# A change to a kernel

A Trainium2 kernel in raw Bass. Each change is traced through the code before it is run; then its result is given, and at the end why.

## The inputs

From the reference program:

~~~python
D_MODEL = 1024
BATCH = 1
SEQ = 256
DEPTH = 2
D_MIX = D_MODEL
D_CONV = D_MIX // 4
D_POOL = D_MIX // 4
D_ATTN = D_MIX // 2
N_HEADS = 4
HEAD_DIM = D_ATTN // (2 * N_HEADS)
V_DIM = 2 * HEAD_DIM
CONV_WIDTH = 31
POOL_WINDOWS = (2, 4, 8, 16)
N_POOL_GROUPS = len(POOL_WINDOWS)
POOL_GROUP_DIM = D_POOL // N_POOL_GROUPS
D_FF = 256 * ((8 * D_MODEL // 3 + 255) // 256)
D_IN = 2 * D_CONV + D_POOL + 3 * D_ATTN
Q_BLOCK = 128
NORM_EPS = 1e-6
GRID_W = 64
CTX_LEN = 256
N_EVEN = (DEPTH + 1) // 2
N_ODD = DEPTH // 2
EPS = 1e-6
FOURIER_GROUPS = 4
FOURIER_GROUP_DIM = 128
FOURIER_WIDTH = FOURIER_GROUPS * FOURIER_GROUP_DIM
CONV_GROUPS = 4
CONV_WIDTH_2 = 512
CONV_K = 3
EVEN_IN = FOURIER_WIDTH + 3 * CONV_WIDTH_2
EVEN_OUT = FOURIER_WIDTH + CONV_WIDTH_2
N_HEADS_2 = 16
N_KV_HEADS = 4
GQA_GROUP = N_HEADS_2 // N_KV_HEADS
HEAD_DIM_2 = 64
Q_DIM = N_HEADS_2 * HEAD_DIM_2
KV_DIM = N_KV_HEADS * HEAD_DIM_2
QKV_OUT = Q_DIM + 2 * KV_DIM
WINDOW = 128
ATT_BLOCK = 128
def setup_inputs(seed=0):
    out = dict(first_inputs(seed))
    for name, value in second_inputs(seed + 1).items():
        if name != "x":
            out[name + "_2"] = value
    return out
def setup_inputs(seed=0):
    import zlib
    import numpy as np
    out = dict(_drawn_inputs(seed))
    spreads = {}
    factors = {'ffn1_norm': 2.698,
     'conv_dw_bias': 2.738,
     'conv_ln_gain': 4.008,
     'conv_ln_bias': 4.471,
     'q_norm': 3.2,
     'k_norm': 3.308,
     'attn_subln': 3.243,
     'ffn2_norm': 3.976,
     'ctx_2': 2.675,
     'b_mod_2': 2.793,
     'norm_mix_g_2': 4.798,
     'norm_ffn_g_2': 12.941,
     'q_norm_g_2': 45.084,
     'k_norm_g_2': 51.369,
     'sink_logit_2': 8.0,
     'b_router_g_2': 34.945,
     'b_router_e_2': 50.732}
    for name, (base, spread) in spreads.items():
        noise = np.random.default_rng([zlib.crc32(name.encode()), seed]).standard_normal(out[name].shape)
        drawn = base * np.exp(spread * noise) if base else spread * noise
        out[name] = __import__('jax').numpy.asarray(drawn.astype(out[name].dtype))
    for name, factor in factors.items():
        out[name] = (out[name] * factor).astype(out[name].dtype)
    return out
~~~

## The kernel

This version passes the check below. Parts that the changes do not touch are left out, as marked.

~~~python
from contextlib import ExitStack
import concourse.bass as bass
import numpy as np
from concourse import mybir
ALU = mybir.AluOpType
ACT = mybir.ActivationFunctionType
X = mybir.AxisListType.X
F32 = mybir.dt.float32
F32R = mybir.dt.float32r
U32 = mybir.dt.uint32
I32 = mybir.dt.int32
P = 128
D = 1024
KD = D // P
SEQ = 256
DEPTH = 2
RAW = 4
RING = 12
SPLIT = 3
PC = 256
BANK = 512
AT = 2048
T_COLS = 4096 + 8 * 36
T_ROUTER = 4096
FF = 2816
MOD_COLS = 3072
MOD_Q = MOD_COLS // 4
FF_UNITS = FF // PC
EPS = 1e-6
HEADS = 4
HD = 64
CONV_W = 31
PAD = CONV_W // 2
TAP_STEPS = (CONV_W + 3) // 4
MIX_ORDER = (3, 4, 5, 6, 0, 1, 7, 8, 2)
ZW = SEQ + 4 * (TAP_STEPS - 1)
EXPERTS = 32
GROUPS = 4
PER_GROUP = EXPERTS // GROUPS
NLOG = GROUPS + EXPERTS
POOL_WINDOWS = (2, 4, 8, 16)
TILES = (4, 2)
BLK = 64
EXTRA = (16, 8)
BLOCKS = tuple(EXPERTS + e for e in EXTRA)
# ... lines 46 to 52 stand in the diff
    for l in range(DEPTH):
        stages += [(f"ffn{2 * l}", 3 * FF_UNITS), (f"in{l}", 9), (f"out{l}", 4), (f"ffn{2 * l + 1}", 3 * FF_UNITS)]
    stages += [("even", 8), ("even_out", 4), ("odd", 6), ("odd_out", 4), ("end", 0)]
    for name, n in stages:
        base[name] = g
        g += n
    return base
def const_table():
    cols, at = [], {}
    def put(name, a):
        a = np.asarray(a, np.float32).reshape(P, -1)
        at[name] = (sum(c.shape[1] for c in cols), a.shape[1])
        cols.append(a)
    i = np.arange(P)
    put("ident", np.eye(P))
    put("tri", i[:, None] < i[None, :])
    put("iota", np.broadcast_to(i, (P, P)))
    put("tokid", i[:, None] + P * (np.arange(8) % 4)[None, :] - 4 * BANK)
    w = 2 * np.pi * (np.outer(i, i) % P) / P
    put("dft_c", np.cos(w))
    put("dft_ns", -np.sin(w))
    t = np.arange(SEQ)
    freq = (np.float32(10000.0) ** (-np.arange(16, dtype=np.float32) / np.float32(16))).astype(np.float32)
    pos = np.stack([t // 64, t % 64], -1).astype(np.float32)
    ang = (pos[:, :, None] * freq).astype(np.float32).astype(np.float64)
    for name, f in (("cos", np.cos), ("sin", np.sin)):
        put(name, f(ang).reshape(2, P, 32).transpose(1, 0, 2))
    at["resident"] = (0, sum(c.shape[1] for c in cols))
# ... lines 81 to 93 left out
def build(nc, A, out):
    G0 = panel_plan()
# ... lines 96 to 100 left out
    R0, R1, R2, R3 = 0, 4096, 4096 + 3072, 4096 + 3072 + 3456
    with ExitStack() as ctx:
        def sb(name, shape, dt=F32):
            return ctx.enter_context(nc.sbuf_tensor(name, shape, dt))
        def sem(name):
            return ctx.enter_context(nc.semaphore(name))
        raw = sb("raw", [P, RAW, KD * PC])
        with nc.sbuf_tensor("expert_ahead", [P, 2 * SPLIT, KD * PC], F32) as ahead:
            pass
        w_hi = sb("w_hi", [P, SPLIT, KD * PC], F32R)
        w_lo = sb("w_lo", [P, SPLIT, KD * PC], F32R)
# ... lines 112 to 120 left out
        W = sb("work", [P, R3 + 6144])
        late_own = sb("expert_late", [P, 2, KD * PC])
# ... lines 123 to 151 left out
        def w(a, n):
            return W[:, a:a + n]
        ident, tri, iota = k("ident"), k("tri"), k("iota")
        hrow = w(R0, 4096).rearrange("p (t d) -> p t d", t=4)
        def gain(n):
            return w(R3 + 1024 if n < 7 else R1 + 1024 if n == 7 else R1 + 2048, D)
        def affine_rows(j):
            return w(R3 + j * BANK, BANK)
# ... lines 160 to 178 left out
        tapw = [w(a, 1024).rearrange("p (q j m) -> p q j m", q=4, j=TAP_STEPS) for a in (R2 + 2048, R3)]
# ... lines 180 to 186 left out
        kn = w(R3, 1024)
        qT = w(R0, 1024).rearrange("p (h n) -> p h n", h=4)
        kT = w(R0 + 1024, 1024).rearrange("p (h n) -> p h n", h=4)
        ndist = w(R3 + 2048, 512).rearrange("p (t n) -> p t n", t=2)
        band = xres[:, 2:4, :].rearrange("p a b -> p (a b)").rearrange("p (t g n) -> p t g n", t=2, g=4)
        rows1 = w(R3 + 2560, 1024).rearrange("p (l n) -> p l n", l=2)
        pool_bd = w(R3 + 3584, 512).rearrange("p (l c n) -> p l c n", l=2, c=2)
        v1 = w(R3 + 4096, 1024).rearrange("p (t n) -> p t n", t=2)
        s1 = w(R3 + 5120, 1024).rearrange("p (b n) -> p b n", b=2)
# ... lines 196 to 199 left out
        on = w(R2 + 1536, 512)
# ... lines 201 to 205 left out
        def mod_sum(f, s, q):
            if f < 3:
                return (w(R0 + 2048 + q * MOD_Q, MOD_Q) if q < 2 else w(R3 + 4096 + (q - 2) * MOD_Q, MOD_Q)) if s == 0 else \
                    (w(R3, MOD_Q), w(R1 + 1024, MOD_Q), once[:, 0, 3072:3072 + MOD_Q], once[:, 1, 3072:3072 + MOD_Q])[q]
            return w(R3 + 2560 + q * MOD_Q, MOD_Q) if q < 2 else once[:, q - 2, 3072:3072 + MOD_Q]
# ... lines 211 to 213 left out
        sc_rows = w(R3, 2048).rearrange("p (s d) -> p s d", s=2)
        sh_rows = w(R3 + 2048, 2048).rearrange("p (s d) -> p s d", s=2)
        g_rows = w(R3 + 4096, 2048).rearrange("p (s d) -> p s d", s=2)
# ... lines 217 to 219 left out
        bT = w(R3, 2048).rearrange("p (j n) -> p j n", j=4)
        cT = w(R3 + 2048, 2048).rearrange("p (j n) -> p j n", j=4)
# ... lines 222 to 227 left out
        kT2 = w(R3, 2048).rearrange("p (h n) -> p h n", h=4)
        v2 = w(R3 + 2048, 1024).rearrange("p (t n) -> p t n", t=4)
        mask = w(R3 + 3072, 1024).rearrange("p (t n) -> p t n", t=2)
        rope_a = w(R3, 1024)
        rope_b = w(R3 + 1024, 1024)
# ... lines 233 to 241 left out
        xT = w(R3 + 5120, 1024).rearrange("p (b n) -> p b n", b=2)
# ... lines 243 to 248 left out
        half_g = w(R3 + 4096, 2 * BANK).rearrange("p (s n) -> p s n", s=2)
# ... lines 250 to 276 left out
        r_turned = r(3328, 4, EXPERTS)
        r_turn = w(R1, 8).rearrange("p (k t) -> p k t", k=2)
        r_xs = r(1376, EXPERTS)
        r_shift = r(1408, EXPERTS)
        r_ex = r(1440, 16, EXPERTS)
        r_ex2 = r(1952, 16, EXPERTS)
        r_exid = r(2464, 16)
        r_s = r(2480, 16, 4)
        r_sl = r(2544, 2, 4)
        r_sli = r(2552, 2, 4).bitcast(I32)
        r_blki = r(2560, 2, 4).bitcast(I32)
        r_ini = r(2568, 2, 4).bitcast(I32)
        r_blkf = r(2576, 2, 4)
        r_inf = r(2584, 2, 4)
        r_more = r(2592, EXPERTS, 7)
        r_blk = r(2816, 8, 64)
        r_is_blk = r(1952, 8, 48)
        r_pos = w(R2 + 2576, 8).rearrange("p (k t) -> p k t", k=2)
        r_main_onehot = r(1440, 8, BLK)
        first_xg = w(R1 + 2048, 1024)
        r_first = w(R1 + 1040, 8 * BLK).rearrange("p (t e n) -> p t e n", t=4, e=2)
        r_onehot = r(256, 8, BLK)
        landed = [sem(f"raw_landed_{i}") for i in range(RAW)]
        mod_landed = [sem(f"mod_half_panel_landed_{i}") for i in range(2)]
        mod_free = [sem(f"mod_half_slot_free_{i}") for i in range(2)]
# ... lines 302 to 311 stand in the diff
        x_landed = sem("x_landed")
        ctx_landed = sem("context_rows_landed")
        ctx_norm_landed = sem("context_norm_rows_landed")
        ctx_gate_landed = sem("context_gate_rows_landed")
        const_landed = sem("const_landed")
        cond_landed = sem("cond_landed")
        bmod_landed = sem("bmod_landed")
        ones_ready = sem("ones_ready")
        cond_zero = sem("cond_cleared")
        ident_landed = sem("resident_consts_landed")
        cond_ready = sem("cond_ready")
        mod_copied = sem("mod_copied")
        mod_stored = sem("mod_stored")
        gain_landed = sem("gain_landed")
        modb_landed = sem("mod_rows_landed")
        gate_landed = sem("gate_rows_landed")
        ms_ready = sem("mean_square_ready")
        sums_ready = sem("square_sums_ready")
        out_tile_done = sem("first_out_tile_done")
        x_part_ready = sem("residual_part_ready")
        rows_ready = sem("router_rows_ready")
        std_ready = sem("std_ready")
        row_ready = sem("row_ready")
        half_row_ready = sem("half_row_ready")
        tr_ready = sem("transposed_ready")
# ... lines 337 to 417 left out
        ex_landed = [sem(f"extra_raw_landed_{m}") for m in range(DEPTH)]
        ex_gathered = [sem(f"extra_gathered_{m}") for m in range(DEPTH)]
        ex_pe = [sem(f"extra_pe_steps_{m}") for m in range(DEPTH)]
        ex_act = [sem(f"extra_act_steps_{m}") for m in range(DEPTH)]
        ex_dve = [sem(f"extra_dve_steps_{m}") for m in range(DEPTH)]
        combined = sem("tile_combined")
        out_stored = sem("out_stored")
        NORMS = [2, 2, 2, 0, 2, 2, 2, 0, 4, 4, 4, 2]
        TILE0 = [sum(NORMS[:n]) for n in range(13)]
        BANK0 = [2 * t for t in TILE0]
        gain_src = {3: A["post_norm"][0], 7: A["post_norm"][1]}
        for l in range(DEPTH):
            gain_src[8 + 2 * l], gain_src[9 + 2 * l] = A["norm_mix_g_2"][l], A["norm_ffn_g_2"][l]
        MODB = [16 * c for c in (1, 12, 12, 16)]
        X_TILE = {0: (1, 2), 1: (4, 6), 2: (8, 9), 3: (11, 13)}
        X_POST = {4: (5, 7), 8: (12, 14)}
        X_COLUMNS = {2: 3, 6: 10, 9: 15, 11: 20}
        STEP = {0: 1, 1: 2, 2: 3, 4: 4, 5: 5, 6: 6, (8, 1): 7, (8, 0): 8, 9: 9, (10, 0): 10, (10, 1): 11, 11: 12}
        GATE = [16 * c for c in (0, 4, 5, 7)]
        PE_STEPS, DVE_STEPS = (6, 5), (4, 2)
        def slot(p):
            return w_hi[:, p % SPLIT, :], w_lo[:, p % SPLIT, :]
        def raw_slot(p):
            return raw[:, p % RAW, :], landed[p % RAW], 16 * (p // RAW + 1)
        MAIN = 6 * EXPERTS
# ... lines 443 to 452 stand in the diff
            if j < 2:
# ... lines 454 to 472 stand in the diff
            return [v.rearrange("p (k n) -> p k n", k=2) for v in pair]
        def T(a, n):
            return t_hi[:, a:a + n], t_lo[:, a:a + n]
        CONST_DMAS = 9
        block = ctx.enter_context(nc.Block())
        @block.sync
# ... lines 479 to 485 stand in the diff
                sp.dma_start(dst.rearrange("p (k n) -> p k n", k=2 if down else KD), src).then_inc(landed_in, 16)
            def cols(wt, c0):
                return wt.rearrange("(k p) n -> p k n", p=P)[:, :, bass.ds(c0, PC)]
            def rows(wt, k0):
                return wt.rearrange("(k p) n -> p k n", p=P)[:, bass.ds(k0, 2), :]
            sp.dma_start(xres[:, 0:2, :], A["x"][0].rearrange("(t p) d -> p t d", p=P)).then_inc(x_landed, 16)
            def mod_load(f, kk, half):
                l, c0 = divmod(f * MOD_COLS, 6 * D)
                a = half * MOD_COLS // 2
                sp.wait_ge(mod_free[half], KD * f + kk + 1)
                sp.dma_start(mod_raw[:, a:a + MOD_COLS // 2],
                             A["w_mod_2"][l][bass.ds(kk * P, P), c0 + a:c0 + a + MOD_COLS // 2]).then_inc(mod_landed[half], 16)
            def ffn(f, wg, wu, wd):
                p0 = G0[f"ffn{f}"]
                def gate(u, j):
                    load(p0 + 3 * u - 1, p0 + j, cols(wg, u * PC))
                def up(u, j):
                    load(p0 + 3 * u, p0 + j + 1, cols(wu, u * PC))
                def down(u, j):
                    load(p0 + 3 * u + 1, p0 + j + 2, rows(wd, u * 2 - 2), True)
                load(p0, p0, cols(wg, 0))
                load(p0 + 1, p0 + 1, cols(wu, 0))
                gate(1, 2)
                up(1, 2)
                down(1, 2)
                if f % 2:
                    sp.wait_ge(x_ready, 2 * f)
                mod_load(f, 0, 0)
                with sp.Fori(0, 2) as i:
# ... lines 515 to 526 left out
                    mod_load(f, 3 * i + 2, 0)
                    down(u + 2, 11)
                    mod_load(f, 3 * i + 2, 1)
                    gate(u + 3, 14)
                    up(u + 3, 14)
                    mod_load(f, 3 * i + 3, 0)
                    down(u + 3, 14)
                gate(10, 29)
                mod_load(f, 6, 1)
                up(10, 29)
                mod_load(f, 7, 0)
                down(10, 29)
                load(p0 + 32, p0 + 32, rows(wd, 20), True)
                mod_load(f, 7, 1)
            def panels(name, wt, starts):
                for j, c0 in enumerate(starts):
                    p = G0[name] + j
                    load(p, p, cols(wt, c0))
            for l in range(DEPTH):
                ffn(2 * l, A["ffn1_w_gate"][l], A["ffn1_w_up"][l], A["ffn1_w_down"][l])
                panels(f"in{l}", A["w_in"][l], [PC * c for c in MIX_ORDER])
                panels(f"out{l}", A["w_out"][l], range(0, 4 * PC, PC))
                ffn(2 * l + 1, A["ffn2_w_gate"][l], A["ffn2_w_up"][l], A["ffn2_w_down"][l])
            def moe(m):
                w1, w3 = (A[n][m].rearrange("e (p k) n -> p e (k n)", k=KD) for n in ("w1_2", "w3_2"))
# ... lines 552 to 613 stand in the diff
                                     part((w1, w3)[j % 2], e, j // 2)).then_inc(ex_landed[m], 16)
                    for h in range(2):
                        sp.dma_start(extra_raw(m, 4 + h).rearrange("p (a n) -> p a n", a=1),
                                     part(w2, e, h)).then_inc(ex_landed[m], 16)
                sp.wait_ge(extra_ready, m + 1)
                used = sp.value_load(extra_used[0:1, m:m + 1], min_val=0, max_val=EXTRA[m])
                with sp.If(used > 0):
                    sp.wait_ge(expert_done, MAIN * (m + 1) - 2)
                    extra_loads(sp.value_load(extra_id[0:1, 0:1], min_val=0, max_val=EXPERTS - 1))
                    with sp.Fori(1, EXTRA[m]) as i:
                        e = sp.value_load(extra_id[0:1, bass.ds(i, 1)], min_val=0, max_val=EXPERTS - 1)
                        sp.wait_ge(ex_pe[m], PE_STEPS[m] * i - (PE_STEPS[m] - 4))
                        extra_loads(e)
                    sp.wait_ge(ex_pe[m], PE_STEPS[m] * EXTRA[m])
                    sp.drain()
                with sp.Else():
                    sp.drain()
            panels("even", A["w_in_even_2"][0], range(0, 8 * PC, PC))
            panels("even_out", A["w_out_even_2"][0], range(0, 4 * PC, PC))
            moe(0)
            panels("odd", A["w_qkv_2"][0], range(0, 6 * PC, PC))
            panels("odd_out", A["w_o_2"][0], range(0, 4 * PC, PC))
            moe(1)
        @block.tensor
        def _(pe):
# ... lines 639 to 642 left out
            def at(pair, *idx):
                return [v[idx] for v in pair]
# ... lines 645 to 661 left out
            def rows_product(p, lhs, nt, out_at):
                pe.wait_ge(w_ready, p + 1)
# ... lines 664 to 671 left out
            def ffn(f, n):
                p0 = G0[f"ffn{f}"]
                def gate_up(u, j, par):
                    for half in range(2):
                        p = p0 + (3 * u - 1 if j else 0) + half
                        pe.wait_ge(w_ready, p + 1)
                        wt = hi3(slot(p0 + j + half))
                        for c in range(2):
                            for kk in range(KD):
                                if isinstance(u, int) and u == 0 and half == 0 and c == 0:
                                    hT_wait(n, kk)
                                mm = product(ps[:, 4 + 2 * par + c, half * PC:(half + 1) * PC],
# ... lines 684 to 686 left out
                def ffn_down(u, p, j, par, start=False):
                    pe.wait_ge(w_ready, p + 1)
# ... lines 689 to 707 left out
                pe.wait_ge(w_ready, p0 + 33)
# ... lines 709 to 725 left out
            def mix1(l):
                n = 4 * l + 1
                p = G0[f"in{l}"]
                po = G0[f"out{l}"]
# ... lines 730 to 737 left out
                def rows_panel(b, bank, half, wait_h=False):
                    pe.wait_ge(w_ready, p + b + 1)
# ... lines 740 to 742 left out
                def chan_panel(b, bank):
                    pe.wait_ge(w_ready, p + b + 1)
# ... lines 745 to 750 left out
                def turned(i, src):
                    pe.wait_ge(qkn_ready, 2 * l + i + 1)
                    for t in range(2):
                        for h in range(4):
                            mm = pe.transpose(ps[:, 4 + 2 * i + t, h * P:(h + 1) * P],
                                              src[:, t * 512 + h * P:t * 512 + (h + 1) * P], ident)
                    mm.then_inc(qkt_ready, 1)
                def scores(i):
                    qt, h = divmod(i, 4)
# ... lines 760 to 772 left out
                def values(i):
                    qt, h = divmod(i, 4)
# ... lines 775 to 827 left out
                def out_part(q, t, kks, first=False, last=False):
                    wt = hi3(slot(po + q))
                    for kk in kks:
                        mm = product(ps[:, 2 * q + t, 0:256], T(2048 + kk * 256 + t * P, P),
                                     at(wt, slice(None), kk, slice(None)), first and kk == kks[0], last and kk == kks[-1])
# ... lines 833 to 845 left out
                pe.wait_ge(w_ready, p + 8)
# ... lines 847 to 850 left out
                pe.wait_ge(w_ready, p + 9)
# ... lines 852 to 886 left out
                for q in range(3):
                    pe.wait_ge(w_ready, po + q + 1)
                    out_part(q, 0, (2, 3), first=True)
                attended_T(0)
                pe.wait_ge(lnvar_ready, l + 1)
                for q in range(3):
                    out_part(q, 1, (2, 3), first=True)
# ... lines 894 to 911 left out
                pe.wait_ge(w_ready, po + 4)
                for t in range(2):
                    mm = out_part(3, t, tuple(range(KD)), first=True, last=True)
# ... lines 915 to 929 left out
            def even():
                p = G0["even"]
# ... lines 932 to 937 left out
                pe.wait_ge(w_ready, p + 1)
# ... lines 939 to 948 left out
                def chans(pp, b0):
                    pe.wait_ge(w_ready, pp + 1)
# ... lines 951 to 965 left out
                def along_seq(i):
                    s, grp = divmod(i, 4)
# ... lines 968 to 987 left out
                for q in range(3):
                    rows_product(G0["even_out"] + q, hT4,
                                 4, lambda t: ps[:, 2 * t + q // 2, (q % 2) * 256:(q % 2) * 256 + 256])
                last = G0["even_out"] + 3
                pe.wait_ge(w_ready, last + 1)
# ... lines 993 to 997 left out
            def moe(m):
# ... lines 999 to 1007 left out
                for s in streams_of(n):
                    for kk in range(KD):
                        hT_wait(n, kk, s)
                        for part, half in enumerate((t_hi, t_lo)):
                            mm = pe.matmul(ps[0:2 * NLOG, 0, s * 256:s * 256 + 256], router_split(kk), half[:, hT_at(n, kk, s)],
                                           start=kk == 0 and part == 0, stop=kk == KD - 1 and part == 1)
# ... lines 1014 to 1054 left out
                    rows = xg[own, :].rearrange("s (p k) -> s k p", k=KD)
                    for kk in range(KD):
                        mm = pe.transpose(ps[:, 0, kk * BLK:(kk + 1) * BLK], rows[:, kk, :], ident[own, own])
                    return mm
                def up_half(par, h, w1, w3):
                    for j in range(4):
                        kk = 4 * h + j
                        first = pe.matmul(ps[0:BLK, 1, :], xT[:, par, kk * BLK:(kk + 1) * BLK],
                                          w1[:, j * BANK:(j + 1) * BANK], start=kk == 0, stop=kk == KD - 1)
                        mm = pe.matmul(ps[BLK:P, 1, :], xT[:, par, kk * BLK:(kk + 1) * BLK],
                                       w3[:, j * BANK:(j + 1) * BANK], start=kk == 0, stop=kk == KD - 1)
                    return first, mm
                def turn_gu(par):
                    rows = gusb[:, par, :].rearrange("s (p c) -> s c p", c=4)
                    for c in range(4):
                        mm = pe.transpose(ps[:, 2, c * P:(c + 1) * P], rows[:, c, :], ident)
                    return mm
                def down_half(par, h, w2):
                    for j in range(2):
                        c = 2 * h + j
                        for half in range(2):
                            mm = pe.matmul(ps[BLK * half:BLK * half + BLK, 3, :], am[:, par, c * BLK:(c + 1) * BLK],
                                           w2[:, j * D + half * BANK:j * D + (half + 1) * BANK], start=c == 0, stop=c == 3)
                    return mm
                def turn_rows(b, par):
# ... lines 1080 to 1116 stand in the diff
                    turn_gu(par).then_inc(gt_ready, 1)
                def spread(slot, tiles, bank=4, start=True, stop=True):
                    for t in tiles:
                        for part in range(2):
                            for half in range(2):
                                h = slice(BLK * half, BLK * half + BLK)
                                mm = pe.matmul(ps[:, bank + 2 * (t % 2) + half, :], token_onehot[h, slot, t, :],
                                               y_parts[h, slot, part, :], start=start and part == 0, stop=stop and part == 1)
                    return mm
                def sums(b, par, second):
                    if m == 0:
                        pe.wait_ge(y_copied, b0 + b + 1)
                        if second or not isinstance(b, int) or b:
                            pe.wait_ge(sum_added, 2 * b + second)
                        spread(par, (2, 3) if second else (0, 1)).then_inc(sum_ready, 1)
                    elif not second:
                        pe.wait_ge(y_copied, b0 + b + 1)
                        spread(par, (0, 1), start=isinstance(b, int) and b == 0, stop=False)
                def block_of(b, par, last=False, fresh=False, first_sum=True, second_sum=True):
# ... lines 1136 to 1142 stand in the diff
                up_of(0, 0)
                pe.wait_ge(table_ready, m + 1)
                slot_table(2, 4, r_onehot, nb + EXTRA[m])
# ... lines 1146 to 1153 stand in the diff
                block_of(EXPERTS - 1, 1, last=True)
                sums(EXPERTS - 3, 1, 1)
                pe.wait_ge(extra_ready, m + 1)
                used = pe.value_load(extra_used[0:1, m:m + 1], min_val=0, max_val=EXTRA[m])
                with pe.If(used > 0):
                    pe.wait_ge(mact_ready, b0 + EXPERTS)
                    pe.wait_ge(y_copied, b0 + EXPERTS - 1)
                    if m == 0:
                        pe.wait_ge(sum_added, 2 * (EXPERTS - 2))
                    with pe.Fori(0, EXTRA[m]) as i:
                        pe.wait_ge(ex_gathered[m], 16 * i + 16)
                        rows = xg[0:BLK, :].rearrange("s (p k) -> s k p", k=KD)
                        for kk in range(KD):
                            mm = pe.matmul(ps[:, 0, kk * BLK:(kk + 1) * BLK], rows[:, kk, :], ident[0:BLK, 0:BLK],
                                           start=True, stop=True)
                        mm.then_inc(ex_pe[m], 1)
                        pe.wait_ge(ex_landed[m], 96 * i + 96)
                        pe.wait_ge(ex_act[m], 3 * i + 1)
                        for h in range(2):
                            _, mm = up_half(0, h, extra_raw(m, 2 * h), extra_raw(m, 2 * h + 1))
                        mm.then_inc(ex_pe[m], 1)
                        pe.wait_ge(ex_act[m], 3 * i + 2)
                        turn_gu(0).then_inc(ex_pe[m], 1)
                        pe.wait_ge(ex_dve[m], DVE_STEPS[m] * i + 1)
                        for h in range(2):
# ... lines 1179 to 1191 left out
                down_of(EXPERTS - 1, 1, EXPERTS - 1)
# ... lines 1193 to 1204 left out
            def odd():
                p = G0["odd"]
# ... lines 1207 to 1209 left out
                pe.wait_ge(w_ready, p + 1)
# ... lines 1211 to 1224 left out
                for b in range(4):
                    t, j = divmod(b, 2)
# ... lines 1227 to 1238 left out
                def scores(i):
                    hp, qt = divmod(i, 2)
# ... lines 1241 to 1256 left out
                def values(i):
                    hp, qt = divmod(i, 2)
# ... lines 1259 to 1274 left out
                for q in range(4):
                    rows_product(G0["odd_out"] + q, lambda kk, t: T(kk * 256 + t * P, P), 2,
# ... lines 1277 to 1279 left out
            odd()
            moe(1)
        @block.scalar
        def _(act):
            def load(dst, src, s):
                act.dma_start(dst, src).then_inc(s, 16)
# ... lines 1286 to 1288 left out
            def split(p, j=None, i12=0):
                j = p if j is None else j
                src, landed_in, count = raw_slot(j)
                act.wait_ge(landed_in, count + 16 * 12 // RAW * i12)
                if not isinstance(p, int) or p >= SPLIT:
                    act.wait_ge(panel_done, p - SPLIT + 1)
                act.copy(slot(j)[0], src).then_inc(w_hi_ready, 1)
# ... lines 1296 to 1300 left out
            def square(n, src, a, b, col):
                act.drain()
                return act.activation(square_out(n)[:, a:b], src[:, a:b], ACT.Square, scale=D ** -0.5,
# ... lines 1304 to 1309 left out
            def evict(n, s=0):
                i = streams_of(n).index(s)
                for j in range(4):
                    act.wait_ge(tr_ready, BANK0[n] + 4 * i + j + 1)
                    for kk in (2 * j, 2 * j + 1):
# ... lines 1315 to 1317 left out
                        elif n == 10:
# ... lines 1319 to 1338 left out
            def norm(n, mid=None):
# ... lines 1340 to 1345 left out
                elif n in (1, 5):
# ... lines 1347 to 1350 left out
                elif n in (2, 6):
# ... lines 1352 to 1368 left out
            def ffn(f):
                p0 = G0[f"ffn{f}"]
# ... lines 1371 to 1393 left out
                else:
                    with act.Fori(0, 2) as i:
# ... lines 1396 to 1401 left out
            def mix1(l):
                p = G0[f"in{l}"]
# ... lines 1404 to 1512 left out
            def norm_rows(n):
                l, v = divmod(n - 8, 2)
# ... lines 1515 to 1523 left out
            for l in range(DEPTH):
                norm(4 * l)
                ffn(2 * l)
                norm(4 * l + 1, mid=G0[f"in{l}"] + 2)
# ... lines 1528 to 1530 left out
            def even():
                p = G0["even"]
# ... lines 1533 to 1556 left out
                def chan_copy(i):
                    s, grp = divmod(i, 4)
# ... lines 1559 to 1574 left out
            def moe(m):
# ... lines 1576 to 1585 left out
                first = 512 if m == 0 else 768
                for t in range(nt):
                    square(n, xres[:, t, :], 0, first, t)
                for t in range(nt):
                    act.wait_ge(x_part_ready, X_COLUMNS[n] + (t if m == 0 else 0) + 1)
                    sq = square(n, xres[:, t, :], first, D, 4 + t)
# ... lines 1592 to 1623 left out
                def up_copy(b, par):
                    act.wait_ge(expert_done, MAIN * m + (6 * b + 2 if not isinstance(b, int) or b else 4))
                    if m == 0 and isinstance(b, int) and b == 0:
# ... lines 1627 to 1634 left out
                def block_of(b, par, last=False, next_rows=True):
                    up_copy(b, par)
                    if next_rows and not last:
                        rows_T(b + 1, 1 - par)
                    tanh(b, par)
                first_rows_T()
                block_of(0, 0, next_rows=False)
                block_of(1, 1)
                with act.Fori(1, EXPERTS // 2 - 1) as i:
                    for v in range(2):
                        block_of(2 * i + v, v)
                block_of(EXPERTS - 2, 0)
                block_of(EXPERTS - 1, 1, last=True)
                act.wait_ge(extra_ready, m + 1)
                used = act.value_load(extra_used[0:1, m:m + 1], min_val=0, max_val=EXTRA[m])
                with act.If(used > 0):
                    with act.Fori(0, EXTRA[m]) as i:
# ... lines 1652 to 1664 left out
                if m == 0:
                    act.wait_ge(expert_done, MAIN)
                    split(G0["odd"])
# ... lines 1668 to 1674 left out
                    split(G0["odd"] + 1)
                    root(STEP[10, 1], 2, 2)
            def odd():
                p = G0["odd"]
# ... lines 1679 to 1697 left out
                act.copy(w(R3 + 2048, 1024), psf[:, 6 * BANK:8 * BANK]).then_inc(v2_ready, 1)
                for b in range(4):
                    t, j = divmod(b, 2)
# ... lines 1701 to 1736 left out
            odd()
# ... lines 1738 to 1743 left out
        def _(dve):
            def spread(v, shape):
                return v.unsqueeze(len(shape) - 1).to_broadcast(shape)
            def rest(dst, src, hi):
                return dve.tensor_tensor(dst, src, hi.bitcast(F32), ALU.subtract)
            def split(p, j=None):
# ... lines 1750 to 1752 left out
                rest(lo, raw_slot(j)[0], hi).then_inc(w_ready, 1)
# ... lines 1754 to 1780 left out
            dve.memset(w(R3 + 3584, 512), 0.0)
# ... lines 1782 to 1784 left out
            def sum_squares(n, src, a, b, col):
                o = (b - a) * (col % 2) if b - a < BANK else 0
                dve.tensor_tensor_reduce(dve_square_out(n)[:, o:o + b - a], src[:, a:b], src[:, a:b], 1 / D, 0.0,
# ... lines 1788 to 1806 left out
            def hT_rest(n, s=0):
                i = streams_of(n).index(s)
                for j in range(4):
                    dve.wait_ge(hT_hi, BANK0[n] + 4 * i + j + 1)
                    if n == 10:
                        part = affine_rows(j).rearrange("p (k n) -> p k n", k=2)
                        two = lambda v: v[:, 0:4096].rearrange("p (k s n) -> p k s n", s=2, n=256)[:, 2 * j:2 * j + 2, s, :]
                        dve.tensor_copy(two(t_hi), part)
                        dve.drain()
                        rest(two(t_lo), part, two(t_hi)).then_inc(hT_lo, 1)
# ... lines 1817 to 1823 left out
            def ffn_tile(f, t):
                if t == 0:
                    dve.wait_ge(out_tile_done, f + 1)
                else:
                    dve.wait_ge(panel_done, G0[f"ffn{f}"] + 33)
# ... lines 1829 to 1914 left out
            def ffn(f):
                p0 = G0[f"ffn{f}"]
                def mod_piece(kk, half, b):
# ... lines 1918 to 1922 left out
                    for q in (2 * half, 2 * half + 1):
                        n = mod_width(f, b, q)
                        if n:
                            rows, total = mod_raw[:, q * MOD_Q:q * MOD_Q + n], mod_sum(f, b, q)[:, 0:n]
                            if isinstance(kk, int) and kk == 0:
# ... lines 1928 to 1955 left out
                def middle(i, v):
                    order = [(3 * i + 1 + x // 4, x // 2 % 2, x % 2) for x in range(12)]
                    unit(4 * i + v, v % 2, v, tuple((x,) for x in order[3 * v - 6:3 * v - 3]))
# ... lines 1959 to 1963 left out
                else:
                    with dve.Fori(0, 2) as i:
# ... lines 1966 to 1975 left out
            def head_norm(src, dst, nh, gain_row, scale, count, mid):
# ... lines 1977 to 1982 left out
                dve.tensor_tensor(d3, src.rearrange("p (h n) -> p h n", n=HD), spread(rs[:, 0:nh], [P, nh, HD]), ALU.mult)
# ... lines 1984 to 1986 left out
            def mix1(l):
                p = G0[f"in{l}"]
# ... lines 1989 to 2011 left out
                def bias_and_max(i):
                    qt, h = divmod(i, 4)
# ... lines 2014 to 2131 left out
            for l in range(DEPTH):
# ... lines 2133 to 2138 left out
                split(G0[f"in{l}"] + 2)
# ... lines 2140 to 2149 left out
            def gated_residual_4(first_panel):
# ... lines 2151 to 2156 left out
                pair = lambda v, s: v[:, s, a].unsqueeze(1).to_broadcast([P, 2, 512])
# ... lines 2158 to 2163 left out
                for s in range(2):
                    dve.tensor_tensor(hrow[:, 2 * s:2 * s + 2, a], xres[:, 2 * s:2 * s + 2, a], pair(sc_rows, s), ALU.mult)
# ... lines 2166 to 2178 left out
            def gated_residual_2(first_panel):
# ... lines 2180 to 2183 left out
                for q in range(4):
                    a = slice(q * 256, (q + 1) * 256)
                    pair = lambda v: v[:, 0, a].unsqueeze(1).to_broadcast([P, 2, 256])
                    dve.wait_ge(panel_done, first_panel + q + 1)
                    dve.tensor_tensor(parts, ps[:, 2 * q:2 * q + 2, 0:256], pair(g_rows), ALU.mult)
# ... lines 2189 to 2193 left out
                    dve.tensor_tensor(hrow[:, 0:2, a], xres[:, 0:2, a], pair(sc_rows), ALU.mult)
                dve.drain().then_inc(x_ready, 1)
                gated_stats(11)
            def even():
                p = G0["even"]
# ... lines 2199 to 2228 left out
                def fourier_rest(i):
                    s, grp = divmod(i, 4)
# ... lines 2231 to 2263 left out
            def moe(m):
# ... lines 2265 to 2316 left out
                first = r_first[:, 0:nt, :, :]
                wide = lambda v: v.unsqueeze(3).to_broadcast([P, nt, 2, BLK])
                dve.tensor_tensor(first, iota[:, 0:BLK].unsqueeze(1).unsqueeze(1).to_broadcast([P, nt, 2, BLK]),
                                  wide(pos_ps[:, :, 0:2]), ALU.is_equal)
                dve.drain()
                dve.tensor_tensor(first, first, wide(r_mem[:, 0:nt, 0:2]), ALU.mult)
# ... lines 2323 to 2351 left out
                src = r_nx
                for sh, dst in zip((1, 2, 4, 8, 16), (r_xs, r_t1, r_xs, r_t1, r_xs)):
                    dve.tensor_copy(dst[:, 0:sh], src[:, 0:sh])
                    dve.tensor_tensor(dst[:, sh:], src[:, sh:], src[:, 0:EXPERTS - sh], ALU.add)
                    dve.drain()
                    src = dst
# ... lines 2358 to 2465 left out
                def out_rows(b, done):
                    prepare(b % 2, slot_info[:, b, :])
                    dve.wait_ge(expert_done, MAIN * m + done)
# ... lines 2469 to 2478 left out
                def block_of(b):
                    if b >= 3:
                        add_sums(b - 3, 1)
                    out_rows(b - 1, 6 * b + 4)
                    if b >= 2:
                        add_sums(b - 2, 0)
                    act_rows(b, b % 2)
                act_rows(0, 0)
                for b in range(1, EXPERTS):
                    block_of(b)
                add_sums(EXPERTS - 3, 1)
                used = dve.value_load(extra_used[0:1, m:m + 1], min_val=0, max_val=EXTRA[m])
                with dve.If(used > 0):
                    with dve.Fori(0, EXTRA[m]) as i:
# ... lines 2493 to 2508 left out
                out_rows(EXPERTS - 1, MAIN)
# ... lines 2510 to 2522 left out
                if m == 0:
                    stats(0)
                    split(G0["odd"])
                    hT_rest(10, 0)
                    stats(1)
                    split(G0["odd"] + 1)
# ... lines 2529 to 2549 left out
            def odd():
                p = G0["odd"]
# ... lines 2552 to 2625 left out
            odd()
            moe(1)
        @block.gpsimd
        def _(pool):
            def moe(m):
# ... lines 2631 to 2633 left out
                def rows_in(b, par):
                    if isinstance(b, int):
# ... lines 2636 to 2648 left out
                with pool.Fori(2, EXPERTS // 2) as i:
# ... lines 2650 to 2653 left out
                with pool.If(used > 0):
                    pool.wait_ge(xgt_ready, b0 + EXPERTS)
                    pool.wait_ge(mact_ready, b0 + EXPERTS)
                    with pool.Fori(0, EXTRA[m]) as i:
# ... lines 2658 to 2669 left out
            def mod_bias(f):
                l, c0 = divmod(f * MOD_COLS, 6 * D)
# ... lines 2672 to 2681 left out
            def load(dst, src, s):
                pool.dma_start(dst, src).then_inc(s, 16)
# ... lines 2684 to 2705 left out
            load(w(R3 + 2048, 512), consts("ndist"), const_landed)
            load(xres[:, 2:4, :].rearrange("p a b -> p (a b)"), consts("band"), const_landed)
            load(w(R3 + 2560, 1024), A["rows1"].partition_broadcast(P), const_landed)
# ... lines 2709 to 2737 left out
    I = {n: np.asarray(v) for n, v in inputs.items()}
# ... lines 2739 to 2774 left out
~~~

## The check

Each version is built for the chip and then run in the instruction-level simulator with its race detector on. The run must end, and the outputs must be finite and agree with the reference within bounds. A version can fail by a data race, a semaphore race, a deadlock, NaN or inf, wrong values, a read of memory that it has not written, or a refusal by the build. The simulator fills memory that was never written with NaN and refuses most reads of bytes that still belong to an earlier tile. The race detector takes semaphore waits and drains, with what follows from them, as order. Queue order serves between TensorE's matmuls and transposes, except in the row-tile case below; on another engine it does not order a compute instruction's write after an earlier compute instruction's read, whatever the distance. It also counts as data races, when nothing orders them, two engines on one PSUM bank and 32-partition quadrant, reads included; two matmuls from different row tiles of one tiling mode into one bank and quadrant; and two Pool instructions in which different Q7 cores both read or both write the same 16 partitions, the cores being counted from each operand's start partition. A wait on an engine's compute instruction covers its earlier compute instructions. Most reads of SBUF or PSUM bytes last written under another tensor's name are refused, padding included.

## Change 1, to the kernel above

~~~diff
--- before.py
+++ after.py
@@ -46,7 +46,10 @@
 HEADS2 = 16
 BIG = 1e30
 SCRATCH = 2048
-LATE = (3, 4)
+SLOTS = (19, 20)
+ROUNDS = 3
+WIDE = tuple(ROUNDS * n for n in SLOTS)
+TURN = (1, 0)
 def panel_plan():
     base, g = {}, 0
     stages = []
@@ -302,10 +305,8 @@
         mod_scaled = sem("mod_products_added")
         mod_reduced = sem("mod_sums_over_partitions")
         router_landed = sem("router_w_landed")
-        expert_landed = [sem(f"expert_raw_landed_{i}") for i in range(RING)]
+        expert_landed = [sem(f"expert_raw_landed_{i}") for i in range(max(SLOTS))]
         expert_done = sem("expert_panel_done")
-        late_landed = sem("expert_late_landed")
-        once_landed = sem("expert_once_landed")
         w_hi_ready = sem("w_hi_ready")
         w_ready = sem("w_ready")
         panel_done = sem("panel_done")
@@ -443,10 +444,12 @@
         SPLIT_PANELS = (G0["odd"], G0["end"])
         def expert_raw(m, x):
             if x < RAW:
-                return raw[:, (SPLIT_PANELS[m] + x) % RAW, :]
+                return raw[:, (SPLIT_PANELS[m] + x + TURN[m]) % RAW, :]
             if x < RAW + 2 * SPLIT:
                 return ahead[:, x - RAW, :]
-            return w(R3 + (x - RAW - 2 * SPLIT) * KD * PC, KD * PC)
+            if x < RING:
+                return w(R3 + (x - RAW - 2 * SPLIT) * KD * PC, KD * PC)
+            return once_raw(x - RING) if x < RING + 4 else late_raw(x - RING - 4)
         def once_raw(i):
             return once[:, i // 2, i % 2 * KD * PC:(i % 2 + 1) * KD * PC]
         def late_raw(j):
@@ -454,19 +457,19 @@
                 return late_own[:, j, :]
             return w(R0 + 1024, KD * PC) if j == 2 else xres[:, 2:4, :].rearrange("p a b -> p (a b)")
         def extra_raw(m, x):
-            return expert_raw(m, x + 5)
+            return expert_raw(m, x + RAW)
         def up_panel(b, j):
             return 6 * b - 2 + j if not isinstance(b, int) or b else j
         def down_panel(b, h):
             return 6 * b + 8 + h if not isinstance(b, int) or b < EXPERTS - 1 else 6 * b + 4 + h
-        def ring_up(m, b, j):
-            return (j, 4 + j, 10 + j, 12 + j - LATE[m])[b] if b < 4 else 6 * b - 6 - LATE[m] + j
-        def ring_down(m, b, h):
-            return 8 + h if b == 0 else 6 * b + 4 - LATE[m] + h - 4 * (b == EXPERTS - 1)
-        def ring_back(m, n):
-            return 16 + LATE[m] if n < 2 * RING else RING
+        def slot_of(m, y):
+            return y % SLOTS[m] if y < WIDE[m] else (y - WIDE[m]) % RING
+        def use_of(m, y):
+            return y // SLOTS[m] + 1 if y < WIDE[m] else ROUNDS + (y - WIDE[m]) // RING + 1
+        def slot_back(m, y):
+            return SLOTS[m] if y < WIDE[m] + RING else RING
         def slot_uses(x):
-            return 16 if x < (MAIN - 4 - LATE[0]) % RING else 15
+            return ROUNDS + (MAIN - WIDE[0] - x + RING - 1) // RING if x < RING else ROUNDS if x < SLOTS[0] else 0
         def hi3(pair):
             return [v.rearrange("p (k n) -> p k n", k=KD) for v in pair]
         def hi3_down(pair):
@@ -479,7 +482,7 @@
         def _(sp):
             def load(p, j, src, down=False):
                 if j in (G0["odd"], G0["odd"] + 1, G0["odd"] + 2, G0["odd"] + 3):
-                    sp.wait_ge(expert_done, MAIN - 4 + j - G0["odd"])
+                    sp.wait_ge(expert_done, (MAIN - 11, MAIN - 2, MAIN - 1, MAIN)[j - G0["odd"]])
                 elif j >= RAW:
                     sp.wait_ge(w_ready, p - RAW + 1)
                 dst, landed_in, _ = raw_slot(j)
@@ -552,62 +555,60 @@
                 w2 = A["w2_2"][m].rearrange("e (p c) n -> p e (c n)", c=4)
                 def part(wt, e, h):
                     return wt[:, bass.ds(e, 1), h * 2048:(h + 1) * 2048]
-                def expert_load(y, n, src):
-                    sp.wait_ge(expert_done, MAIN * m + y - ring_back(m, n) + 1)
-                    first_load(n % RING, src)
                 def first_load(x, src):
                     sp.dma_start(expert_raw(m, x).rearrange("p (a n) -> p a n", a=1), src).then_inc(expert_landed[x], 16)
-                def once_load(i, src):
-                    sp.dma_start(once_raw(i).rearrange("p (a n) -> p a n", a=1), src).then_inc(once_landed, 16)
-                def up_part(e, j):
-                    return part((w1, w3)[j % 2], e, j // 2)
-                def late_load(j):
-                    sp.dma_start(late_raw(j).rearrange("p (a n) -> p a n", a=1),
-                                 up_part(3, j)).then_inc(late_landed, 16)
-                def block_loads(e, like, first=0):
-                    for j in range(first, 4):
-                        expert_load(up_panel(e, j), ring_up(m, like, j), up_part(e, j))
+                def source(y):
+                    if y < 4:
+                        return part((w1, w3)[y % 2], 0, y // 2)
+                    e, j = divmod(y + 2, 6)
+                    return part((w1, w3)[j % 2], e, j // 2) if j < 4 else part(w2, e - 1, j - 4)
+                def load_ahead(y):
+                    first_load(y, source(y))
+                def expert_load(y, like, src):
+                    sp.wait_ge(expert_done, MAIN * m + y - slot_back(m, like) + 1)
+                    first_load(slot_of(m, like), src)
+                def block_loads(e, like):
+                    for j in range(4):
+                        if up_panel(like, j) >= SLOTS[m]:
+                            expert_load(up_panel(e, j), up_panel(like, j), part((w1, w3)[j % 2], e, j // 2))
                     for h in range(2):
-                        expert_load(down_panel(e - 1, h), ring_down(m, like - 1, h), part(w2, e - 1, h))
+                        expert_load(down_panel(e - 1, h), down_panel(like - 1, h), part(w2, e - 1, h))
                 if m == 1:
                     sp.wait_ge(expert_done, MAIN)
-                for j in range(2):
-                    late_load(j)
+                for y in (16, 17):
+                    load_ahead(y)
                 if m == 1:
                     sp.wait_ge(panel_done, G0["odd"] + 6)
-                    once_load(1, up_part(2, 3))
-                    once_load(3, part(w2, 1, 1))
-                for j in range(4):
-                    sp.wait_ge(w_ready, SPLIT_PANELS[m] + j - RAW + 1)
-                    first_load(j, up_part(0, j))
-                    if m == 1 and j == 0:
+                    for y in (13, 15):
+                        load_ahead(y)
+                for o in range(4):
+                    sp.wait_ge(w_ready, SPLIT_PANELS[m] + o - RAW + 1)
+                    load_ahead((o - TURN[m]) % RAW)
+                    if m == 1 and o == 0:
                         sp.wait_ge(sc_ready, 32)
-                        late_load(3)
+                        load_ahead(19)
                 out0 = (G0["even_out"], G0["odd_out"])[m]
                 for i in (1, 2, 3):
                     sp.wait_ge(panel_done, out0 + i + 1)
-                    for n in (4 + (out0 + i) % SPLIT, 4 + SPLIT + (out0 + i) % SPLIT):
-                        first_load(n, up_part(1, n - 4) if n < 8 else part(w2, 0, n - 8))
+                    for y in (4 + (out0 + i) % SPLIT, 4 + SPLIT + (out0 + i) % SPLIT):
+                        load_ahead(y)
                 sp.wait_ge(logit_ready, 2 * m + 1)
-                for j in (2, 3)[:2 - m]:
-                    once_load(j - 2, up_part(2, j))
-                for h in range(2 - m):
-                    once_load(2 + h, part(w2, 1, h))
+                for y in ((12, 13, 14, 15), (12, 14))[m]:
+                    load_ahead(y)
                 sp.wait_ge(rows_ready, TILES[0] + TILES[1] * m)
-                for j in range(2):
-                    first_load(ring_up(m, 2, j), up_part(2, j))
+                for y in (10, 11):
+                    load_ahead(y)
                 sp.wait_ge(first_product, 2 * m + 2)
                 sp.wait_ge(h_stored, 64 if m == 0 else 96)
-                late_load(2)
-                block_loads(3, 3, first=LATE[m])
-                for e in (4, 5, 6):
+                load_ahead(18)
+                for e in range(3, 13):
                     block_loads(e, e)
-                with sp.Fori(3, EXPERTS // 2 - 1) as i:
+                with sp.Fori(6, EXPERTS // 2 - 1) as i:
                     for v in (1, 2):
-                        block_loads(2 * i + v, 6 + v)
+                        block_loads(2 * i + v, 12 + v)
                 block_loads(EXPERTS - 1, EXPERTS - 1)
                 for h in range(2):
-                    expert_load(down_panel(EXPERTS - 1, h), ring_down(m, EXPERTS - 1, h), part(w2, EXPERTS - 1, h))
+                    expert_load(down_panel(EXPERTS - 1, h), down_panel(EXPERTS - 1, h), part(w2, EXPERTS - 1, h))
                 def extra_loads(e):
                     for j in range(4):
                         sp.dma_start(extra_raw(m, j).rearrange("p (a n) -> p a n", a=1),
@@ -1080,37 +1081,30 @@
                     if isinstance(b, int):
                         pe.wait_ge(xg_landed[m][par], 8 * (b - par))
                     turn(par).then_inc(xgt_ready, 1)
-                def panel(n, later=0):
-                    x = n % RING
-                    pe.wait_ge(expert_landed[x], 16 * slot_uses(x) * m + 16 * (n // RING + 1) + later)
+                def panel(y, later=0):
+                    x = slot_of(m, y)
+                    pe.wait_ge(expert_landed[x], 16 * slot_uses(x) * m + 16 * use_of(m, y) + later)
                     return expert_raw(m, x)
                 def up_of(b, par, between=None):
-                    like = b if isinstance(b, int) else 4 + par
-                    later = 0 if isinstance(b, int) else 8 * (b - par) - 32
+                    like = b if isinstance(b, int) else 12 + par
+                    later = 0 if isinstance(b, int) else 8 * (b - par) - 96
                     pe.wait_ge(xT_ready, b0 + b + 1)
                     for h in range(2):
                         if h and between is not None:
                             between()
                         if h and not isinstance(b, int):
                             pe.wait_ge(xg_landed[m][1 - par], 8 * (b + par))
-                        if like == 2 and h:
-                            pe.wait_ge(once_landed, 64 * (m + 1))
-                            pair = once_raw(0), once_raw(1)
-                        elif like == 3:
-                            pe.wait_ge(late_landed, 16 * sum(LATE[:m + 1]))
-                            pair = [late_raw(j) if j < LATE[m] else panel(ring_up(m, like, j)) for j in (2 * h, 2 * h + 1)]
-                        else:
-                            pair = [panel(ring_up(m, like, j), later) for j in (2 * h, 2 * h + 1)]
+                        pair = [panel(up_panel(like, j), later) for j in (2 * h, 2 * h + 1)]
                         first, mm = up_half(par, h, *pair)
                         first.then_inc(expert_done, 1)
                         mm.then_inc(expert_done, 1)
                 def down_of(b, par, like, fresh=False):
-                    later = 0 if isinstance(b, int) else 8 * (b - par) - 32
+                    later = 0 if isinstance(b, int) else 8 * (b - par) - (80 if par else 96)
                     pe.wait_ge(mact_ready, b0 + b + 1)
                     if not fresh:
                         pe.wait_ge(y_copied, b0 + b)
                     for h in range(2):
-                        w2 = once_raw(2 + h) if like == 1 else panel(ring_down(m, like, h), later)
+                        w2 = panel(down_panel(like, h), later)
                         down_half(par, h, w2).then_inc(expert_done, 1)
                 def turn_up(b, par):
                     pe.wait_ge(gu_ready, b0 + b + 1)
@@ -1136,7 +1130,7 @@
                     up_of(b, par, (lambda: sums(b - 3, 1 - par, 1)) if second_sum else None)
                     if not last:
                         turn_rows(b + 1, 1 - par)
-                    down_of(b - 1, 1 - par, b - 1 if isinstance(b, int) else 4 + 1 - par, fresh)
+                    down_of(b - 1, 1 - par, b - 1 if isinstance(b, int) else 12 - par, fresh)
                     if first_sum:
                         sums(b - 2, par, 0)
                     turn_up(b, par)
@@ -1146,8 +1140,9 @@
                 turn_up(0, 0)
                 block_of(1, 1, fresh=m == 0, first_sum=False, second_sum=False)
                 block_of(2, 0, second_sum=False)
-                block_of(3, 1)
-                with pe.Fori(2, EXPERTS // 2 - 1) as i:
+                for b in range(3, 12):
+                    block_of(b, b % 2)
+                with pe.Fori(6, EXPERTS // 2 - 1) as i:
                     for v in range(2):
                         block_of(2 * i + v, v)
                 block_of(EXPERTS - 2, 0)
~~~

### Trace

1. The diff in order.
- Constants: `LATE` goes; `SLOTS`, `ROUNDS`, `WIDE = (57, 60)` and `TURN` come.
- Semaphores: `expert_landed` grows to 20; `late_landed` and `once_landed` go.
- Maps: `expert_raw` gains slots 12 to 15 (`once_raw`) and 16 to 19 (`late_raw`), and raw slots turn by `TURN`; `extra_raw` starts at slot 4; `slot_of`, `use_of`, `slot_back` and `slot_uses` replace the ring maps.
- SP `load`: new `expert_done` thresholds for the odd panels.
- SP `moe`: `load_ahead` and `source` replace the special loads; static blocks 3 to 12, then `sp.Fori(6, EXPERTS // 2 - 1)`.
- PE: `panel`, `up_of` and `down_of` use the new maps; in `block_of` the loop's `like` becomes `12 - par`; blocks 3 to 11 are static, then `pe.Fori(6, ...)`.

2. Constants and slot maps. MAIN is 192. For m=0, `y % 19` holds to y=56, then `(y - 57) % 12`. Panel y=57 takes slot 0, last held by y=38, and `slot_back` gives 19 through y=68; y=69 goes back 12 to y=57. For m=1, y=60 takes slot 0 from y=40, and y=72 goes back to y=60. Every step back names the true previous holder.

3. Landing counts. `slot_uses(0)` is 3 + 146//12 = 15: y=0, 19, 38 and twelve from 57 to 189. `slot_uses(3)` is 3 + 143//12 = 14, with last y=180. Slots 12 to 18 have 3 and slot 19 has 0, as in m=0. The m=1 offsets are therefore right. Each reload waits for the previous consumer, so two loads of one slot do not share a semaphore in flight.

4. Raw slots. G0["odd"] is 170 and G0["end"] is 180. In m=0, `(170 + x + 1) % 4` sends x=0,1,2,3 to raw 3,0,1,2. The first-load loop at o=0 waits `w_ready` 167 and loads y=3 into raw 2, which is panel 166's place; o=1, 2, 3 load y=0, 1, 2 into raw 3, 0, 1. In m=1 the turn is 0 and matches directly. Each load waits for the split of that slot's former panel.

5. Can `(MAIN - 11, MAIN - 2, MAIN - 1, MAIN)` free a raw slot too soon? Panel 170 goes to raw 2, x=3, last y=180, needing 181 = MAIN-11. Panel 171 goes to raw 3, x=0, last y=189, needing 190. Panels 172 and 173 need 191 and 192. All four agree exactly.

6. Extra experts take slots 4 to 9. SP waits `MAIN * (m + 1) - 2`, so panels through 189 are consumed. In m=0 these slots last hold y=181 to 186, in m=1 y=184 to 189. `down_of(31)` reads slots 1 and 2, or 10 and 11, outside the extras. The ACT split into `w_hi` waits `expert_done` MAIN, which follows PE's extras.

7. Sources and first loads. `source(8)` is divmod(10, 6) = (1, 4), hence w2 of expert 0, half 0; `source(16)` is expert 3, j=0. m=0 loads 16, 17, 0 to 3, 4 to 9, 12 to 15, 10, 11, 18; then `block_loads(3, 3)` loads 19 on count 1, and 20 and 21 on counts 2 and 3. m=1 adds 19 ahead and skips 16 to 19 in the block. Nothing is missing, and the removed waits on `late_landed` and `once_landed` are replaced by `expert_landed[12..19]`.

8. Slots 12 to 19 now live until y=56 or y=59. Other writers of `once` and R0+1024 during these blocks would be in left-out lines, so this stays undecided from the print.

9. SP's loop. At i=6 it runs `block_loads(13, 13)` and `block_loads(14, 14)`; its last, i=14, loads 29 and 30. Expert 12's down panels, 80 and 81, come in block 13 and wait for counts 69 and 70. Two experts are twelve panels, so fixed slots are right here.

10. PE's `up_of` in the loop. `like` is 12 + par, `later` is 8*(b-par)-96. At b=12 it reads 70 to 73 with later 0; at b=14 the same slots with 16. These are the right slots and counts.

11. Does `down_of` get an expert of the right parity? The call is `down_of(b - 1, 1 - par, ... else 12 - par, fresh)`, where `par` is the block's. At b=12, par=0, the expert is 11 but `like` is 12. Inside, par is 1, so later = 8*(11-1)-80 = 0. The 80 fits like=11, the `like` given is 12.
PE thus reads `panel(80)` and `panel(81)`: m=0 slots 11 and 0 (24 % 12). Expert 11's own panels are 74 and 75, in slots 5 and 6. `expert_landed[11]` must reach 16*5, which y=80 meets after count 69; PE is already at 74. No hang: the down weights of expert 12 are applied to expert 11, and the count goes to 75 and 76.

12. Next trip, b=13, par=1: the expert is 12, `like` is 11, later = 8*12-96 = 0. PE reads y=74 and 75, slots 5 and 6, after `up_of(13)` has taken the count to 80. The landing wait is 16*5 on slot 5, met long before.
Who may overwrite slot 5? `block_loads(14, 14)` loads y=86: (86-57)%12 = 5, with `expert_wait` value 86-12+1 = 75. That count came from the half in step 11, which never read slot 5. So the DMA into slot 5 can be issued in block 12's tail, while PE reads it in block 13 on a wait of 80 that the older load satisfies. Neither side orders the other. y=87 into slot 6, on count 76, does the same.

13. In step 12 the wait meant is the one in `expert_load`: `sp.wait_ge(expert_done, MAIN * m + y - slot_back(m, like) + 1)`; the number 75 stands.

14. Middle and last trips. At b=14 PE reads y=92 in slot 11 for expert 13, later 16; that load needs count 81 and PE is at 86, so no deadlock. At b=29, `like` 11 again reads expert 27's down slots for expert 28, while expert 29's down loads may already be going in. Block 30 is static with `like` 29, so it is correct again. The m=1 loop repeats the fault: y=74 is slot 2, and y=86 writes slot 2 on count 75.

15. Weighing. The maps, counts, thresholds and loads close; the swapped parity in `12 - par` does not. It feeds the wrong down weights to experts 11 to 28, and it separates reads from the counts that guard their slots. The unordered DMA write against the PE read exists on every schedule from block 13 of the first mixture, before any output can be compared. A data race is forecast as the first failure, with wrong values behind it.

Verdict before the run: it fails with a data race (chance of passing: 2 in 100).

### Result

The version failed with a data race.

~~~text
RaceCondition: Single-core race (core 0)
READ(expert_ahead) without proper synchronization with prior op WRITE(expert_ahead) that updates expert_raw_landed_5 to 96, but this READ only waited on expert_raw_landed_5 >= 80. The prior op is SDMA packets on HWDGE queue of SP (qSPDynamicHW) engines 0,1,2,3,4,5,6,7,8,9,10,11,12,13,14,15 (#321 on engine 0).
Prior Instruction I-1235 :  SP DMACopy wait:S[expert_panel_done]>=R[SP_tmp_1232] out=[dt.float32@expert_ahead_set+2048:[[12288, 128], [1, 2048]], R64[SP_bcreg0_lo:SP_bcreg0_hi]] in=[dt.float32@in_w2_2_set:R[SP_tmp_1167][[4096, 128], [1, 2048]], R64[SP_bcreg0_lo:SP_bcreg0_hi]] queue=qSPDynamicHW mode=Copy oob_is_err=True cce_op=AluOpType.bypass single_packet=False ant_dge_precooked=True  update:S[expert_raw_landed_5]+=16
Current Instruction I-11116 :  PE Matmult wait:S[expert_raw_landed_5]>=R[PE_tmp_10983] out=[dt.float32@ps_set+1536:[[4096, 64], [1, 512]]] in=[dt.float32@expert_ahead_set+2048:[[12288, 128], [1, 512]], dt.float32@work_set+4608:[[16768, 128], [1, 64]]] start_tensor_calc=True stop_tensor_calc=False tile_size=(128, 64) tile_position=(0, 0) 
~~~

## Trying a fix

Steps 11 to 13 found this: the READ, I-11116, is expert 12's down half on panel 74, slot 5, waiting for 80; the WRITE, I-1235, is panel 86, raising it to 96. `12 - par` must become `11 + par`, so `like` matches the expert's parity and `down_of`'s `later`.

~~~diff
--- before.py
+++ after.py
@@ -1131,5 +1131,5 @@
                     if not last:
                         turn_rows(b + 1, 1 - par)
-                    down_of(b - 1, 1 - par, b - 1 if isinstance(b, int) else 12 - par, fresh)
+                    down_of(b - 1, 1 - par, b - 1 if isinstance(b, int) else 11 + par, fresh)
                     if first_sum:
                         sums(b - 2, par, 0)
~~~

At b=12 expert 11 now takes panels 74 and 75 with `later` 0; at b=13 expert 12 takes 80 and 81, also with 0; each second block adds 16. Each count in `expert_done` then again marks the panel that `expert_load` reuses. The remaining risk is step 8: slots 12 to 19 live through panel 56 or 59, and a left-out line may use `once` or the R0 range. The printed maps otherwise close, so passing is likely. Chance of passing: 85 in 100.

The patched version passed the check.

The run bears out the try's cause and, in the simulator, clears the doubt about `once` and the R0 range, which rested on left-out lines; the patched version was not run on a chip. The patch cures the fault: each expert in the loop gets its own down panels, and the existing count guards their slots. It adds no wait and leaves the whole change in place. The check asked for no other edit.

## Why change 1 failed

The rule: a count in `expert_done` frees a slot only if the half that raised it, or one before it, made the last read of the slot's old panel, and a read of the refill needs a wait that counts its landing. It comes from the message and the code's own counts.

Before the change, `4 + 1 - par` was safe because its uniform -32 made `later` -16 at b=4, turning `like` 5 into expert 3. The new odd-parity 80 removed that compensation, and `12 - par` gives an odd expert an even `like`, which no multiple of 16 in `later` can mend, since 16 stands for two experts.

A chip would be harmed: the code pairs experts with the wrong down weights even without the race, and the Trainium skill's DMA page says only the full completion count shows that data has landed.

The trace in hindsight. The forecast was right. Steps 11 and 12 decided it. Step 12's "`expert_wait` value" names nothing in the code; step 13 corrects it to the wait in `expert_load`. Step 14's "writes slot 2 on count 75" omits the offset of m=1: `MAIN * m` makes it 192+75 = 267. Step 3's "Each reload waits for the previous consumer" is false in the loop, as step 12 shows: the refill y=86 waits for a count from a half that did not read y=74, so the refill of slot 5 is not kept apart from the read of y=74 in block 13. Step 8 rested on left-out lines; the patched version's pass clears that doubt in the simulator, not on the chip. The second fault, wrong down weights for experts 11 to 28, goes with the same line in the patched version.

To carry over. When a rolled loop's static stand-in index or the count offset that goes with it is changed, evaluate both for the first trip of each parity, with the parity that the callee receives, and check that the panel read is the one meant and that no refill of its slot is let in by a count raised before that read.
